# A change to a kernel

A Trainium2 kernel in raw Bass. Each change is traced through the code before it is run; then its result is given, and at the end why.

## The inputs

From the reference program:

~~~python
D_MODEL = 1024
BATCH = 1
SEQ = 512
DEPTH = 1
HEAD_DIM = 64
HEADS_PER_GROUP = 4
DILATED_GROUPS = ((128, 1), (512, 4), (2048, 16))
N_GROUPS = len(DILATED_GROUPS)
N_ATTN_HEADS = N_GROUPS * HEADS_PER_GROUP
ATTN_WIDTH = N_ATTN_HEADS * HEAD_DIM
ATTN_OUT_WIDTH = HEADS_PER_GROUP * HEAD_DIM
ROT_DIM = HEAD_DIM // 4
ROPE_THETA = 500000.0
BLOCK = 128
POOL_WINDOWS = (2, 4, 8, 16)
POOL_GROUP_WIDTH = 128
POOL_WIDTH = len(POOL_WINDOWS) * POOL_GROUP_WIDTH
N_BRANCHES = 2
IN_WIDTH = 3 * ATTN_WIDTH + POOL_WIDTH + N_BRANCHES * D_MODEL
D_FF = 2816
RMS_EPS = 1e-6
DEPTH_2 = 2
N_A_LAYERS = DEPTH_2 // 2
N_B_LAYERS = DEPTH_2 - N_A_LAYERS
RET_HEADS = 4
RET_QK_DIM = 256
RET_V_DIM = 512
RET_WIDTH = RET_HEADS * RET_V_DIM
RET_QK_WIDTH = RET_HEADS * RET_QK_DIM
RET_CHUNK = 128
ROPE_BASE = 10000.0
SB_HEADS = 8
SB_QK_DIM = 128
SB_V_DIM = 256
SB_QK_WIDTH = SB_HEADS * SB_QK_DIM
SB_WIDTH = SB_HEADS * SB_V_DIM
SB_BLOCK = 128
EPS = 1e-6
_drawn_inputs = setup_inputs
def setup_inputs(seed=0):
    out = dict(first_inputs(seed))
    for name, value in second_inputs(seed + 1).items():
        if name != "x":
            out[name + "_2"] = value
    return out
def setup_inputs(seed=0):
    import zlib
    import numpy as np
    out = dict(_drawn_inputs(seed))
    spreads = {}
    factors = {'ffn1_norm': 3.145,
     'mix_norm': 2.907,
     'pool_scale': 3.282,
     'ffn2_norm': 4.103,
     'ret_norm_post_2': 3.319,
     'kv_norm_2': 4.507,
     'sb_norm_pre_2': 4.259,
     'sb_norm_post_2': 4.973}
    for name, (base, spread) in spreads.items():
        noise = np.random.default_rng([zlib.crc32(name.encode()), seed]).standard_normal(out[name].shape)
        drawn = base * np.exp(spread * noise) if base else spread * noise
        out[name] = __import__('jax').numpy.asarray(drawn.astype(out[name].dtype))
    for name, factor in factors.items():
        out[name] = (out[name] * factor).astype(out[name].dtype)
    return out
~~~

## The kernel

This version passes the check below. Parts that the changes do not touch are left out, as marked.

~~~python
from contextlib import ExitStack, contextmanager
import numpy as np
import concourse.bass as bass
from concourse import mybir
F32 = mybir.dt.float32
F32R = mybir.dt.float32r
ALU = mybir.AluOpType
ACT = mybir.ActivationFunctionType
AX_X = mybir.AxisListType.X
P = 128
TOK = 512
D = 1024
DC = D // P
# ... lines 14 to 16 left out
SLAB = 16 * BLK
RING = 2
BANKS = 4
EPS = 1e-6
# ... lines 21 to 24 left out
KEYS = TOK + 2 * P
POOL_WINDOWS = (2, 4, 8, 16)
PAD = max(POOL_WINDOWS)
RET_HEADS, RET_KC, RET_VC = 4, 2, 4
SB_HEADS, SB_VC = 8, 2
TB = TOK // P
TRI = [TOK - P * m for m in range(TB)]
TRI_AT = [sum(TRI[:m]) for m in range(TB)]
# ... lines 33 to 35 left out
GAINS = ["ffn1_norm", "mix_norm", "ffn2_norm", "final_norm", "ret_norm_pre_2", "ret_norm_post_2",
         "kv_norm_2", "sb_norm_pre_2", "sb_norm_post_2"]
class Count:
    def __init__(self):
        self.k, self.turn, self.per = 0, None, 0
    def at(self, extra=0):
        return self.k + extra if self.turn is None else self.turn * self.per + (self.k + extra)
    def landed(self):
        first = 16 * (self.k // RING + 1)
        return first if self.turn is None else self.turn * (16 * self.per // RING) + first
    def next(self, by=1):
        self.k += by
        return self.at()
# ... lines 49 to 58 left out
def block_kernel(nc, dram, out):
    with ExitStack() as ctx:
        def sb(name, shape, dt=F32, scope=ctx):
            return scope.enter_context(nc.sbuf_tensor(name, shape, dt))
        def sem(name):
            return ctx.enter_context(nc.semaphore(name))
# ... lines 65 to 68 left out
        x_hi = sb("x_hi", [P, DC, TOK], F32R)
        x_lo = sb("x_lo", [P, DC, TOK], F32R)
        tmp = sb("tmp", [P, 6 * TOK])
        ssq = sb("ssq", [P, TOK])
        rstd = sb("rstd", [P, TOK])
        gains = sb("gains", [P, len(GAINS), DC])
        pool_scale = sb("pool_scale", [P, len(POOL_WINDOWS)])
        ident = sb("ident", [P, P])
# ... lines 77 to 93 stand in the diff
            pool_hi = sb("pool_hi", [P, 4, TOK], F32R, scope)
            pool_lo = sb("pool_lo", [P, 4, TOK], F32R, scope)
            with ExitStack() as inner:
                qk_hi = sb("qk_hi", [P, 2, N_GROUPS, TOK], F32R, inner)
                qk_lo = sb("qk_lo", [P, 2, N_GROUPS, TOK], F32R, inner)
                va_hi = sb("va_hi", [P, TB, N_GROUPS, 256], F32R, inner)
# ... lines 100 to 112 left out
        with ExitStack() as scope:
            y_ret = sb("y_ret", [P, DC, TOK], F32, scope)
# ... lines 115 to 124 left out
        with ExitStack() as scope:
            y_sb = sb("y_sb", [P, DC, TOK], F32, scope)
            kv_hi = sb("kv_hi", [P, DC, TOK], F32R, scope)
            kv_lo = sb("kv_lo", [P, DC, TOK], F32R, scope)
            skq_hi = sb("skq_hi", [P, 2, TOK], F32R, scope)
            skq_lo = sb("skq_lo", [P, 2, TOK], F32R, scope)
            sv_hi = sb("sv_hi", [P, TB, 256], F32R, scope)
            sv_lo = sb("sv_lo", [P, TB, 256], F32R, scope)
            sp_hi = sb("sp_hi", [P, TRI_COLS], F32R, scope)
            sp_lo = sb("sp_lo", [P, TRI_COLS], F32R, scope)
            s_gate = sb("s_gate", [P, SB_VC, TOK], F32, scope)
            so_hi = sb("so_hi", [P, SB_VC, TOK], F32R, scope)
            so_lo = sb("so_lo", [P, SB_VC, TOK], F32R, scope)
        acc = ctx.enter_context(nc.psum_tensor("acc", [P, BANKS, TOK], F32))
# ... lines 139 to 145 stand in the diff
        const_ready = sem("const_ready")
        w_hi_ready = sem("w_hi_ready")
        w_ready = sem("w_ready")
        seg_done = sem("seg_done")
        acc_free = sem("acc_free")
        att_full = sem("att_full")
        att_free = sem("att_free")
        fn_ready = sem("fn_ready")
        prob_ready = sem("prob_ready")
        turned = sem("turned")
        stage_ready = sem("stage_ready")
        mixed = sem("mixed")
# ... lines 158 to 163 stand in the diff
        block = ctx.enter_context(nc.Block())
        @block.sync
        def _(sp):
            n = Count()
            def fetch(src, cols=SLAB):
                sp.wait_ge(w_ready, n.at(1))
                slot = n.k % RING
                sp.dma_start(raw[:, slot, 0:cols], src).then_inc(raw_landed[slot], 16)
                n.next()
            def ffn(name):
                with loop(sp, FC // 2, (n, 2)) as i:
                    for j in range(2):
                        fetch(dram[name + "_up"][2 * i + j])
                with loop(sp, DC, (n, 2)) as i:
# ... lines 178 to 184 stand in the diff
            for i in range(2):
                fetch(dram["mix_pool"][i])
            for g in range(N_GROUPS):
                fetch(dram["mix_v"][g])
            fetch(dram["pool_w"], 4 * BLK)
# ... lines 190 to 202 left out
            with loop(sp, RET_HEADS - 1, (n, 8)) as i:
                for j in range(2, 6):
                    fetch(dram["ret_head"][i, j])
                for j in range(2):
                    fetch(dram["ret_head"][i + 1, j])
                for j in range(2):
                    fetch(dram["ret_out"][i, j])
            for j in range(2, 6):
# ... lines 211 to 218 stand in the diff
            with loop(sp, SB_HEADS // 2 - 1, (n, 8)) as i:
                for j in range(2):
                    fetch(dram["sb_g"][2 * i + (j + 1)])
                    fetch(dram["sb_out"][2 * i + j])
                    fetch(dram["sb_kq"][2 * i + (j + 2)])
# ... lines 224 to 227 left out
            for c in range(DC):
                sp.wait_ge(h_ready, c + 1)
                sp.dma_start(out[:, c, :], h[:, c, :]).then_inc(out_landed, 16)
            sp.wait_ge(out_landed, 16 * DC)
        FFN_SEGS = FC * 2 + DC * 2
        MIX_SEGS = 3 * 2 + 3 * 2 + 2 * 2 + 4 + 3 * 2 + DC * 4 + DC
        @block.gpsimd
# ... lines 235 to 241 stand in the diff
            pool.wait_ge(seg_done, 2 * FFN_SEGS + MIX_SEGS)
            for dst, name in ((rope_b, "rope_b"), (decay, "decay")):
                pool.dma_start(dst[:], dram[name]).then_inc(ret_landed, 16)
        @block.scalar
        def _(act):
            n, s, u, b = Count(), Count(), Count(), Count()
            val, turn = Count(), Count()
            def prep():
                slot = n.k % RING
                act.wait_ge(raw_landed[slot], n.landed())
                if s.k:
                    act.wait_ge(seg_done, s.at())
                nc.scalar.activation(w_hi[:, slot, :], raw[:, slot, :], ACT.Copy).then_inc(w_hi_ready, 1)
                n.next()
            def split_val(dst, src):
                act.wait_ge(val_ready, val.next())
                nc.scalar.activation(dst, src, ACT.Copy).then_inc(hi_ready, 1)
# ... lines 259 to 268 stand in the diff
                    split_val(dst[:, c, :], t(c % 4))
            def ffn():
                norm(x_hi)
                with loop(act, FC // 2, (n, 2), (s, 4), (u, 4)) as i:
                    for j in range(2):
                        prep()
                        act.wait_ge(seg_done, s.at(1))
                        nc.scalar.activation(t(j), acc[:, u.k % BANKS, :], ACT.Silu).then_inc(fn_ready, 1)
                        act.wait_ge(acc_free, u.at(BANKS + 2))
                        nc.scalar.activation(g_hi[:, 2 * i + j, :], t(2 + j), ACT.Copy).then_inc(hi_ready, 1)
                        s.next(2)
                        u.next(2)
                with loop(act, DC // 4, (n, 8), (s, 8), (u, 4)):
                    for j in range(8):
# ... lines 283 to 290 stand in the diff
                split_acc(stage_hi[:, o * TOK:(o + 1) * TOK], acc[:, u.k % BANKS, :], 1)
                s.next()
                u.next()
            def rope_done(g, o):
                b.next()
# ... lines 296 to 306 left out
            def attend(a):
                def exps(k):
# ... lines 309 to 311 left out
                    nc.scalar.activation(tmp[:, at:at + KEYS], tmp[:, at:at + KEYS], ACT.Exp,
                                         bias=neg_max[:, k:k + 1],
# ... lines 314 to 353 left out
            with loop(act, DC // 4, (n, 6), (s, 16), (u, 16), (val, 4)) as i:
                for j in range(2):
# ... lines 356 to 358 left out
                    for k in range(2):
                        prep()
                        for o in range(2):
                            act.wait_ge(seg_done, s.next())
                            nc.scalar.activation(t(4 + o), acc[:, u.k % BANKS, :], ACT.Sigmoid).then_inc(fn_ready, 1)
                            u.next()
                        split_val(m_hi[:, 4 * i + (2 * j + k), :], t(2 * k))
            with loop(act, DC // 4, (n, 2), (s, 4), (u, 4)):
                for j in range(2):
                    prep()
# ... lines 369 to 376 stand in the diff
            def ret_rope(o):
                prep()
                rope_split_b(o)
                s.next(2)
# ... lines 381 to 388 left out
            def gate(dst):
                prep()
                for o in range(2):
                    act.wait_ge(acc_free, u.next() + BANKS)
                    nc.scalar.activation(dst[:, o, :], dst[:, o, :], ACT.Silu).then_inc(fn_ready, 1)
# ... lines 394 to 421 left out
                    u.next(4)
            for o in range(2):
                ret_rope(o)
            with loop(act, RET_HEADS - 1, (n, 8), (s, 20), (u, 20), (b, RET_BANKS), (val, 2 * RET_KC + RET_VC)):
# ... lines 426 to 435 stand in the diff
                    split_acc(skq_hi[:, o, :], acc[:, u.k % BANKS, :], 1)
                    s.next()
                    u.next()
            def sb_v():
                prep()
                for o in range(2):
                    split_acc(sv_hi[:, 2 * o:2 * o + 2, :],
                              acc[:, u.k % BANKS, :].rearrange("p (k c) -> p k c", k=2), 1)
                    s.next()
                    u.next()
            z, e = tmp[:, 0:TRI_COLS], tmp[:, TRI_COLS:2 * TRI_COLS]
            def sb_soft():
                b.next(TB)
                act.wait_ge(val_ready, val.next())
                nc.scalar.activation(e, e, ACT.Exp).then_inc(act_step, 1)
                act.wait_ge(act_step, step.next())
                nc.scalar.activation(e, e, ACT.Ln, bias=1.0).then_inc(fn_ready, 1)
# ... lines 453 to 462 left out
            def sb_body(first, last):
# ... lines 464 to 468 left out
                for o in range(2):
                    act.wait_ge(acc_free, u.next() + BANKS)
                    nc.scalar.activation(s_gate[:, o, :], s_gate[:, o, :], ACT.Silu).then_inc(fn_ready, 1)
# ... lines 472 to 475 left out
                if not last:
                    sb_kq()
                sb_gated()
                if not last:
# ... lines 480 to 497 stand in the diff
                slot = n.k % RING
                dve.wait_ge(w_hi_ready, n.at(1))
                tt(w_lo[:, slot, :], raw[:, slot, :], w_hi[:, slot, :].bitcast(F32), ALU.subtract).then_inc(w_ready, 1)
                n.next()
            def link(ins):
                ins.then_inc(dve_step, 1)
                dve.wait_ge(dve_step, step.next())
            def low(dst, src, hi_part, done=op_ready):
                dve.wait_ge(hi_ready, hi.next())
                tt(dst, src, hi_part.bitcast(F32), ALU.subtract).then_inc(done, 1)
                if done is op_ready:
# ... lines 509 to 535 stand in the diff
                        dve.wait_ge(fn_ready, fn.next())
                        dve.wait_ge(seg_done, s.next(2))
# ... lines 538 to 543 stand in the diff
                    for j in range(4):
                        prep()
                        prep()
                        dve.wait_ge(seg_done, s.next(2))
# ... lines 548 to 566 stand in the diff
                settle()
                low(stage_lo[:, cols], acc[:, u.k % BANKS, :], stage_hi[:, cols])
                tt(t(o), acc[:, u.k % BANKS, :], rope_a[:, 0, :], ALU.mult).then_inc(acc_free, 1)
                s.next()
                u.next()
            def rope_done(g, o, split_after):
                dve.wait_ge(att_full, b.next())
                tt(t(2 + o), att[:, (b.k - 1) % BANKS, :], rope_a[:, 1, :], ALU.mult).then_inc(att_free, 1)
                dve.wait_ge(att_free, b.at(BANKS))
                dve.wait_ge(acc_free, u.at(BANKS - split_after))
                tt(t(o), t(o), t(2 + o), ALU.add).then_inc(val_ready, 1)
# ... lines 578 to 588 left out
            def attend(a):
# ... lines 590 to 599 left out
                def stage(k):
                    at, bank = KEYS * (k % 2), u.k + 2 * k
# ... lines 602 to 613 left out
                for k in range(UNITS):
                    if k + 2 < UNITS:
                        scores(k + 2)
                    done = step.at()
# ... lines 618 to 629 left out
            for i, window in enumerate(POOL_WINDOWS):
# ... lines 631 to 641 left out
                src, reach = rows[0], 1
                while reach < window:
                    dst = rows[2] if src is rows[1] else rows[1]
                    link(tt(dst[:, PAD:], src[:, PAD:], src[:, PAD - reach:width - reach], ALU.add))
                    src, reach = dst, 2 * reach
# ... lines 647 to 669 left out
            with loop(dve, DC // 4, (n, 6), (s, 16), (u, 16), (fn, 8), (hi, 4), (op, 4)) as i:
                for j in range(2):
# ... lines 672 to 678 left out
                    for k in range(2):
                        prep()
                        s.next(2)
                        for o in range(2):
                            dve.wait_ge(fn_ready, fn.next())
                            tt(t(2 * k + o), t(4 + o), t(2 * k + o), ALU.mult).then_inc(acc_free, 1)
                            u.next()
                        dve.wait_ge(acc_free, u.at(BANKS))
                        tt(t(2 * k), t(2 * k), t(2 * k + 1), ALU.add).then_inc(val_ready, 1)
                        low(m_lo[:, 4 * i + (2 * j + k), :], t(2 * k), m_hi[:, 4 * i + (2 * j + k), :])
            nc.vector.memset(ssq[:], 0.0).then_inc(ssq_ready, 1)
            sq.next()
            with loop(dve, DC // 4, (n, 2), (s, 4), (u, 4), (step, 4), (sq, 4)) as i:
                for j in range(2):
                    prep()
                    for o in range(2):
                        c = 4 * i + (2 * j + o)
                        dve.wait_ge(seg_done, s.next())
# ... lines 697 to 708 stand in the diff
                settle()
                x1, x2 = acc[:, u.k % BANKS, :], acc[:, (u.k + 1) % BANKS, :]
                u.next(2)
                cos, sin = rope_b[:, 0, :], rope_b[:, 1, :]
                tt(t(0), x1, cos, ALU.mult)
                tt(t(1), x2, sin, ALU.mult)
                tt(t(2), x1, sin, ALU.mult)
                tt(t(3), x2, cos, ALU.mult).then_inc(acc_free, 2)
            def rope_sums(o, since=0):
                dve.wait_ge(acc_free, u.at(BANKS - since))
                tt(t(0), t(0), t(1), ALU.subtract).then_inc(val_ready, 1)
                tt(t(2), t(2), t(3), ALU.add).then_inc(val_ready, 1)
# ... lines 721 to 740 left out
            def ret_body(head, last):
# ... lines 742 to 762 left out
                for c in range(RET_VC):
                    ins = tt(r_out[:, c, :], r_out[:, c, :], att[:, (b.k - 1) % BANKS, :], ALU.subtract)
# ... lines 765 to 770 left out
                for c in range(RET_VC):
                    dve.wait_ge(fn_ready, fn.next())
                    ins = tt(r_out[:, c, :], r_out[:, c, :], r_gate[:, c, :], ALU.mult)
# ... lines 774 to 778 left out
                dve.wait_ge(dve_step, gated)
                for c in range(RET_VC):
                    tt(r_out[:, c, :], r_out[:, c, :], rstd[:], ALU.mult).then_inc(val_ready, 1)
# ... lines 782 to 788 left out
                    rope_sums(1)
                for j in range(2):
                    prep()
                    for o in range(4):
                        c = 4 * j + o
# ... lines 794 to 799 stand in the diff
            with loop(dve, RET_HEADS - 1, (n, 8), (s, 20), (u, 20), (b, RET_BANKS), (fn, RET_VC + 1),
                      (hi, 4 + TB + RET_VC + 2 * RET_KC), (step, 2 + 3 + 1), (sq, RET_VC),
# ... lines 802 to 830 stand in the diff
                for o in range(2):
                    low(skq_lo[:, o, :], acc[:, u.k % BANKS, :], skq_hi[:, o, :], acc_free)
                    s.next()
                    u.next()
            def sb_v():
                prep()
                for o in range(2):
                    low(sv_lo[:, 2 * o:2 * o + 2, :], acc[:, u.k % BANKS, :].rearrange("p (k c) -> p k c", k=2),
                        sv_hi[:, 2 * o:2 * o + 2, :], acc_free)
                    s.next()
                    u.next()
            def sb_out(first, last):
                for c in range(first, last):
                    dve.wait_ge(seg_done, s.next())
                    tt(y_sb[:, c, :], acc[:, u.k % BANKS, :], y_sb[:, c, :], ALU.add).then_inc(acc_free, 1)
                    u.next()
# ... lines 847 to 852 left out
            def sb_body(first, last):
                prep()
                settle()
                for m in range(TB):
                    at, bank = TRI_AT[m], b.k % BANKS
# ... lines 858 to 875 left out
                for m in range(TB):
                    zm = z[:, TRI_AT[m]:TRI_AT[m] + TRI[m]]
                    dve.wait_ge(att_full, b.next())
                    tt(zm, zm, att[:, (b.k - 1) % BANKS, 0:TRI[m]], ALU.subtract).then_inc(att_free, 1)
# ... lines 880 to 882 left out
                for d in range(SB_VC):
                    dve.wait_ge(att_full, b.next())
                    dve.wait_ge(fn_ready, fn.next())
                    tt(s_gate[:, d, :], s_gate[:, d, :], att[:, (b.k - 1) % BANKS, :], ALU.mult).then_inc(att_free, 1)
                for d in range(SB_VC):
                    low(so_lo[:, d, :], s_gate[:, d, :], so_hi[:, d, :])
# ... lines 889 to 903 stand in the diff
            op, sq, prob = Count(), Count(), Count()
            staged = Count()
            mm = nc.tensor.matmul
            def slab():
                pe.wait_ge(w_ready, n.at(RING + 1))
                slot = n.k % RING
                n.next()
                return lambda i, width=BLK: (w_hi[:, slot, i * width:(i + 1) * width],
                                             w_lo[:, slot, i * width:(i + 1) * width])
            def bank():
                pe.wait_ge(acc_free, u.at(1))
                u.next()
                return acc[:, (u.k - 1) % BANKS, :]
            def side_bank():
                pe.wait_ge(att_free, b.at(1))
                b.next()
                return att[:, (b.k - 1) % BANKS, :]
            def passes(dst, still, move, first, last):
                mm(dst, still[0], move[0], start=first, stop=False)
                mm(dst, still[0], move[1], start=False, stop=False)
                return mm(dst, still[1], move[0], start=False, stop=last)
            def project(w, first_block, x, chunks=DC, wait=None):
                dst = bank()
                for c in range(chunks):
                    if wait is not None:
                        pe.wait_ge(op_ready, op.at(wait - op.k + c + 1))
                    last = passes(dst, w(first_block + c), (x[0][:, c, :], x[1][:, c, :]), c == 0, c == chunks - 1)
                last.then_inc(seg_done, 1)
            def values(x, blocks):
                w = slab()
                for k in range(TB):
                    if k % 2 == 0:
                        dst = bank()
                    for c in range(DC):
                        last = passes(dst[:, 256 * (k % 2):256 * (k % 2) + 256],
                                      (x[0][:, c, blocks[k]], x[1][:, c, blocks[k]]), w(c, 256), c == 0, c == DC - 1)
                    if k % 2:
                        last.then_inc(seg_done, 1)
            def mean_square(skip=0, mean=mean_d):
                pe.wait_ge(ssq_ready, sq.at())
                dst = side_bank()
                b.next(skip)
                mm(dst, mean[:], ssq[:], start=True, stop=True).then_inc(att_full, 1 + skip)
            x = (x_hi, x_lo)
            def pair(wait=None):
                w = slab()
                dst = bank(), bank()
                for c in range(DC):
                    if wait is not None:
                        pe.wait_ge(op_ready, wait + c + 1)
                    for o in range(2):
                        last = passes(dst[o], w(o * DC + c), (x[0][:, c, :], x[1][:, c, :]), c == 0, c == DC - 1)
                        if c == DC - 1:
                            last.then_inc(seg_done, 1)
            def ffn(adds):
                sq.next(adds)
                mean_square()
                at = op.k
                op.next(DC)
                with loop(pe, FC // 2, (n, 2), (u, 4), (op, 2)):
                    for j in range(2):
                        pair(at if j == 0 else None)
                    op.next(2)
                with loop(pe, DC // 4, (n, 8), (u, 4)):
                    for j in range(4):
                        dst = bank()
                        for half in range(2):
                            w = slab()
                            k0 = half * FC // 2
                            if j == 0:
                                pe.wait_ge(op_ready, op.at(k0 + FC // 2 - FC))
                            for k in range(FC // 2):
                                last = passes(dst, w(k), (g_hi[:, k0 + k, :], g_lo[:, k0 + k, :]),
                                              k0 + k == 0, k0 + k == FC - 1)
                            last.then_inc(seg_done, 1)
            pe.wait_ge(const_ready, 1)
            ffn(DC)
            plain = [slice(P * k, P * k + P) for k in range(TB)]
# ... lines 982 to 984 left out
            normed = op.k
# ... lines 986 to 1008 left out
            def attend(a):
# ... lines 1010 to 1028 left out
                first = u.k
# ... lines 1030 to 1086 left out
            op.next(DC)
            with loop(pe, DC // 4, (n, 2), (u, 4)):
                for j in range(2):
                    w = slab()
                    project(w, 0, (m_hi, m_lo), wait=at if j == 0 else None)
# ... lines 1092 to 1102 stand in the diff
                for m in range(TB):
                    dst = side_bank()
                    for c in range(RET_KC):
                        ins = passes(dst[:, 0:TRI[m]], (rqk_hi[:, 1, c, plain[m]], rqk_lo[:, 1, c, plain[m]]),
                                     (rqk_hi[:, 0, c, P * m:], rqk_lo[:, 0, c, P * m:]), c == 0, c == RET_KC - 1)
                    ins.then_inc(att_full, 1)
# ... lines 1109 to 1111 left out
                pe.wait_ge(op_ready, op.at())
                pe.wait_ge(acc_free, u.at(BANKS - 2))
                for c in range(RET_VC):
                    dst = side_bank()
                    for m in range(TB):
                        cols = slice(TRI_AT[m], TRI_AT[m] + TRI[m])
                        ins = passes(dst[:, P * m:], (rv_hi[:, m, P * c:P * c + P], rv_lo[:, m, P * c:P * c + P]),
                                     (rs_hi[:, cols], rs_lo[:, cols]), m == 0, m == TB - 1)
                    ins.then_inc(att_full, 1)
                pair()
                pe.wait_ge(op_ready, op.next())
                mm(side_bank(), mean_v[:], t(4), start=True, stop=True).then_inc(att_full, 1)
# ... lines 1124 to 1129 left out
                normed = op.k
                op.next(RET_VC)
                if not last:
                    op.next(2 * RET_KC)
                for j in range(2):
                    w = slab()
# ... lines 1136 to 1153 stand in the diff
                project(w, 0, kv)
                project(w, DC, x)
            def sb_out():
                pe.wait_ge(op_ready, op.at())
                w = slab()
# ... lines 1159 to 1165 stand in the diff
                pair()
                if not first:
                    sb_out()
                pe.wait_ge(op_ready, op.next())
                for m in range(TB):
                    dst = side_bank()
                    for k in range(m, TB):
# ... lines 1173 to 1175 left out
                        ins = mm(dst[:, P * (k - m):TRI[m]], still[:], sp_lo[:, cols], start=False, stop=k == TB - 1)
                    ins.then_inc(att_full, 1)
                if not last:
                    sb_kq()
                pe.wait_ge(op_ready, op.next())
                pe.wait_ge(acc_free, u.at(BANKS - 2 - (0 if first else DC) - (0 if last else 2)))
                for d in range(SB_VC):
                    dst = side_bank()
                    for m in range(TB):
                        cols = slice(TRI_AT[m], TRI_AT[m] + TRI[m])
                        ins = passes(dst[:, P * m:], (sv_hi[:, m, P * d:P * d + P], sv_lo[:, m, P * d:P * d + P]),
                                     (sp_hi[:, cols], sp_lo[:, cols]), m == 0, m == TB - 1)
                    ins.then_inc(att_full, 1)
# ... lines 1189 to 1196 stand in the diff
                    sb_body(False, False)
            sb_body(False, True)
            sb_out()
            sq.next(DC)
            mean_square()
# ... lines 1202 to 1206 left out
def lay_out(a):
# ... lines 1208 to 1241 left out
    kv, sbi, sbo = a["w_kv_2"], a["sb_w_in_2"][0], tiles(a["sb_w_out_2"][0])
# ... lines 1243 to 1251 left out
def constants():
# ... lines 1253 to 1277 left out
    first = np.arange(1, PAD + 1, dtype=f)
# ... lines 1279 to 1287 left out
def kernel(**inputs):
# ... lines 1289 to 1293 left out
    arrays, dram = {}, {}
    for name, a in laid.items():
        a = np.ascontiguousarray(a)
        arrays[f"in_{name}"] = a
        dram[name] = nc.dram_tensor(f"in_{name}", a.shape, mybir.dt.from_np(a.dtype), kind="ExternalInput").ap()
# ... lines 1299 to 1302 left out
~~~

## The check

Each version is built for the chip and then run in the instruction-level simulator with its race detector on. The run must end, and the outputs must be finite and agree with the reference within bounds. A version can fail by a data race, a semaphore race, a deadlock, NaN or inf, wrong values, a read of memory that it has not written, or a refusal by the build. The simulator fills memory that was never written with NaN and refuses most reads of bytes that still belong to an earlier tile. The race detector takes semaphore waits and drains, with what follows from them, as order. Queue order serves between TensorE's matmuls and transposes, except in the row-tile case below; on another engine it does not order a compute instruction's write after an earlier compute instruction's read, whatever the distance. It also counts as data races, when nothing orders them, two engines on one PSUM bank and 32-partition quadrant, reads included; two matmuls from different row tiles of one tiling mode into one bank and quadrant; and two Pool instructions in which different Q7 cores both read or both write the same 16 partitions, the cores being counted from each operand's start partition. A wait on an engine's compute instruction covers its earlier compute instructions. Most reads of SBUF or PSUM bytes last written under another tensor's name are refused, padding included.

## Change 1, to the kernel above

~~~diff
--- before.py
+++ after.py
@@ -77,17 +77,22 @@
         mean_d = sb("mean_d", [P, P])
         mean_v = sb("mean_v", [P, P])
         diag_neg = sb("diag_neg", [P, P])
-        signs = sb("signs", [P, 3, P])
         rot_r = sb("rot_r", [P, P], F32R)
         tri_r = sb("tri_r", [P, P], F32R)
         ones_r = sb("ones_r", [P, P], F32R)
         eps = sb("eps", [P, 1])
+        signs = tmp[:, 4 * TOK:4 * TOK + 3 * P].rearrange("p (k c) -> p k c", k=3)
         o_tok = rstd[:].rearrange("p (k d) -> p k d", d=HEAD)
         def t(i, width=TOK):
             return tmp[:, i * TOK:i * TOK + width]
         with ExitStack() as scope:
             g_hi = sb("g_hi", [P, FC, TOK], F32R, scope)
             g_lo = sb("g_lo", [P, FC, TOK], F32R, scope)
+            gsq = sb("gsq", [P, TOK], F32, scope)
+            mean_eps = sb("mean_eps", [P, P], F32, scope)
+            gain_sq = sb("gain_sq", [P, DC], F32, scope)
+            gain_ret = sb("gain_ret", [P, DC], F32, scope)
+            eps_sq = sb("eps_sq", [P, 1], F32, scope)
         with ExitStack() as scope:
             o_hi = sb("o_hi", [P, 2, TOK], F32R, scope)
             o_lo = sb("o_lo", [P, 2, TOK], F32R, scope)
@@ -139,7 +144,7 @@
         att = ctx.enter_context(nc.psum_tensor("att", [P, BANKS, TOK], F32))
         raw_landed = [sem(f"raw_landed{i}") for i in range(RING)]
         const_landed = sem("const_landed")
-        x_landed = sem("x_landed")
+        x_landed = [sem(f"x_landed{c}") for c in range(DC)]
         mix_landed = sem("mix_landed")
         ret_landed = sem("ret_landed")
         out_landed = sem("out_landed")
@@ -158,6 +163,7 @@
         val_ready = sem("val_ready")
         hi_ready = sem("hi_ready")
         op_ready = sem("op_ready")
+        sq_ready = sem("sq_ready")
         ssq_ready = sem("ssq_ready")
         dve_step = sem("dve_step")
         h_ready = sem("h_ready")
@@ -178,7 +184,7 @@
                     for j in range(2):
                         fetch(dram[name + "_down"][2 * i + j], FC // 2 * BLK)
             for c in range(DC):
-                sp.dma_start(h[:, c, :], dram["x"][:, c, :]).then_inc(x_landed, 16)
+                sp.dma_start(h[:, c, :], dram["x"][:, c, :]).then_inc(x_landed[c], 16)
             ffn("ffn1")
             for g in range(N_GROUPS):
                 fetch(dram["mix_qk"][0, g])
@@ -211,8 +217,8 @@
                 fetch(dram["ret_head"][RET_HEADS - 1, j])
             for j in range(2):
                 fetch(dram["ret_out"][RET_HEADS - 1, j])
+            fetch(dram["sb_v"][0])
             fetch(dram["sb_kq"][0])
-            fetch(dram["sb_v"][0])
             fetch(dram["sb_g"][0])
             fetch(dram["sb_kq"][1])
             fetch(dram["sb_v"][1])
@@ -235,7 +241,7 @@
         def _(pool):
             for dst, name in ((gains, "gains"), (pool_scale, "pool_scale"), (ident, "ident"), (mean_d, "mean_d"),
                               (mean_v, "mean_v"), (diag_neg, "diag_neg"), (signs, "signs")):
-                pool.dma_start(dst[:], dram[name]).then_inc(const_landed, 16)
+                pool.dma_start(dst if name == "signs" else dst[:], dram[name]).then_inc(const_landed, 16)
             pool.wait_ge(seg_done, FFN_SEGS)
             for dst, name in ((rope_a, "rope_a"), (band, "band"), (classes, "classes"), (rcount, "rcount")):
                 pool.dma_start(dst[:], dram[name]).then_inc(mix_landed, 16)
@@ -259,10 +265,14 @@
             def split_acc(dst, src, seg):
                 act.wait_ge(seg_done, s.at(seg))
                 nc.scalar.activation(dst, src, ACT.Copy).then_inc(hi_ready, 1)
-            def std_of(skip=0):
+            def std_of(skip=0, bias=eps):
                 bank = b.k % BANKS
                 act.wait_ge(att_full, b.next(1 + skip))
-                nc.scalar.activation(t(5), att[:, bank, :], ACT.Sqrt, bias=eps[:]).then_inc(fn_ready, 1)
+                nc.scalar.activation(t(5), att[:, bank, :], ACT.Sqrt, bias=bias[:]).then_inc(fn_ready, 1)
+            def square(c, src):
+                if c >= 4:
+                    act.wait_ge(ssq_ready, sq.at(c - 3))
+                nc.scalar.activation(t(c % 4), src, ACT.Square).then_inc(sq_ready, 1)
             def norm(dst):
                 std_of()
                 for c in range(DC):
@@ -283,8 +293,13 @@
                         prep()
                         s.next()
                     u.next(4)
+            sq = Count()
+            for c in range(DC):
+                act.wait_ge(x_landed[c], 16)
+                square(c, h[:, c, :])
+            sq.next(DC + 2 * (1 + DC) + 1 + DC + RET_HEADS * RET_VC + DC)
+            prep()
             act.wait_ge(const_ready, 1)
-            prep()
             ffn()
             norm(x_hi)
             def rope_split(o):
@@ -369,8 +384,10 @@
                     s.next(2)
                 u.next(4)
             ffn()
+            std_of(bias=eps_sq)
+            for c in range(DC):
+                split_val(x_hi[:, c, :], t(c % 4))
             std_of()
-            norm(x_hi)
             def rope_split_b(o):
                 for c in range(RET_KC):
                     split_val(rqk_hi[:, o, c, :], t(2 * c))
@@ -426,10 +443,19 @@
                 ret_body(False)
             ret_body(True)
             std_of()
-            std_of()
             for c in range(DC):
-                split_val(x_hi[:, c, :], t(2 * (c % 2)))
-                split_val(kv_hi[:, c, :], t(2 * (c % 2) + 1))
+                act.wait_ge(val_ready, val.next())
+                nc.scalar.activation(y_ret[:, c, :], h[:, c, :], ACT.Square).then_inc(sq_ready, 1)
+            norm(kv_hi)
+            prep()
+            for c in range(2):
+                split_val(x_hi[:, c, :], t(c % 4))
+            for k in range(TB):
+                split_acc(sv_hi[:, k, :], acc[:, u.k % BANKS, 0:256], 1)
+                s.next()
+                u.next()
+            for c in range(2, DC):
+                split_val(x_hi[:, c, :], t(c % 4))
             def sb_kq():
                 prep()
                 for o in range(2):
@@ -480,18 +506,20 @@
                     sb_v()
             act_step, step = sem("act_step"), Count()
             sb_kq()
-            sb_v()
             sb_body(True, False)
             with loop(act, SB_HEADS // 2 - 1, (n, 8), (s, 28), (u, 28), (b, 2 * (2 * TB + SB_VC)),
                       (val, 4), (step, 4)):
                 for j in range(2):
                     sb_body(False, False)
             sb_body(False, True)
+            for c in range(DC):
+                act.wait_ge(acc_free, u.next() + BANKS)
+                square(c, y_sb[:, c, :])
             std_of()
         @block.vector
         def _(dve):
             n, s, u, b = Count(), Count(), Count(), Count()
-            fn, hi, step, sq, prob, mix, op = (Count() for _ in range(7))
+            fn, hi, step, sq, prob, mix, op, squared = (Count() for _ in range(8))
             tt = nc.vector.tensor_tensor
             stt = nc.vector.scalar_tensor_tensor
             def prep():
@@ -509,27 +537,38 @@
                     op.next()
             def settle():
                 dve.wait_ge(op_ready, op.at())
-            def add_square(src, first):
+            def add_square(src, first, weight=None):
                 if first:
                     tt(ssq[:], src, src, ALU.mult).then_inc(ssq_ready, 1)
                 else:
                     dve.wait_ge(ssq_ready, sq.at())
                     link(tt(t(4), src, src, ALU.mult))
+                    if weight is not None:
+                        stt(gsq[:], t(4), weight, gsq[:], ALU.mult, ALU.add)
                     tt(ssq[:], ssq[:], t(4), ALU.add).then_inc(ssq_ready, 1)
+                sq.next()
+            def sum_square(c):
+                dve.wait_ge(sq_ready, squared.next())
+                if c == 0:
+                    nc.vector.tensor_copy(ssq[:], t(0)).then_inc(ssq_ready, 1)
+                else:
+                    dve.wait_ge(ssq_ready, sq.at())
+                    tt(ssq[:], ssq[:], t(c % 4), ALU.add).then_inc(ssq_ready, 1)
                 sq.next()
             def rstd_of(skip=0):
                 dve.wait_ge(fn_ready, fn.next())
                 nc.vector.reciprocal(rstd[:], t(5)).then_inc(att_free, 1 + skip)
                 dve.wait_ge(att_free, b.next(1 + skip) + BANKS)
-            def norm(gain, dst_hi, dst_lo):
+            def norm_chunks(gain, dst_hi, dst_lo, first=0, last=DC):
+                settle()
+                for c in range(first, last + 1):
+                    if c < last:
+                        stt(t(c % 4), h[:, c, :], gain[:, c:c + 1], rstd[:], ALU.mult, ALU.mult).then_inc(val_ready, 1)
+                    if c > first:
+                        low(dst_lo[:, c - 1, :], t((c - 1) % 4), dst_hi[:, c - 1, :])
+            def ffn(gain, final=False):
                 rstd_of()
-                for c in range(DC + 1):
-                    if c < DC:
-                        stt(t(c % 4), h[:, c, :], gains[:, gain, c:c + 1], rstd[:], ALU.mult, ALU.mult).then_inc(val_ready, 1)
-                    if c:
-                        low(dst_lo[:, c - 1, :], t((c - 1) % 4), dst_hi[:, c - 1, :])
-            def ffn(gain):
-                norm(gain, x_hi, x_lo)
+                norm_chunks(gains[:, gain, :], x_hi, x_lo)
                 with loop(dve, FC // 2, (n, 2), (s, 4), (u, 4), (fn, 2), (hi, 2), (op, 2)) as i:
                     for j in range(2):
                         prep()
@@ -538,6 +577,8 @@
                         tt(t(2 + j), t(j), acc[:, (u.k + 1) % BANKS, :], ALU.mult).then_inc(acc_free, 2)
                         u.next(2)
                         low(g_lo[:, 2 * i + j, :], t(2 + j), g_hi[:, 2 * i + j, :])
+                if final:
+                    link(nc.vector.memset(gsq[:], 0.0))
                 nc.vector.memset(ssq[:], 0.0).then_inc(ssq_ready, 1)
                 sq.next()
                 with loop(dve, DC // 4, (n, 8), (s, 8), (u, 4), (step, 4), (sq, 4)) as i:
@@ -548,19 +589,19 @@
                         stt(h[:, 4 * i + j, :], acc[:, u.k % BANKS, :], 0.5, h[:, 4 * i + j, :],
                             ALU.mult, ALU.add).then_inc(acc_free, 1)
                         dve.wait_ge(acc_free, u.next() + BANKS)
-                        add_square(h[:, 4 * i + j, :], False)
+                        add_square(h[:, 4 * i + j, :], False, gain_sq[:, bass.ds(4 * i + j, 1)] if final else None)
             nc.vector.memset(eps[:], EPS).then_inc(w_ready, RING)
+            for c in range(DC):
+                sum_square(c)
             dve.wait_ge(const_landed, 7 * 16)
             nc.vector.tensor_copy(rot_r[:], signs[:, 0, :]).then_inc(acc_free, BANKS)
             nc.vector.tensor_copy(tri_r[:], signs[:, 1, :]).then_inc(att_free, BANKS)
             nc.vector.tensor_copy(ones_r[:], signs[:, 2, :]).then_inc(const_ready, 1)
             dve.wait_ge(const_ready, 1)
-            dve.wait_ge(x_landed, 16 * DC)
-            for c in range(DC):
-                add_square(h[:, c, :], c == 0)
             prep()
             ffn(0)
-            norm(1, x_hi, x_lo)
+            rstd_of()
+            norm_chunks(gains[:, 1, :], x_hi, x_lo)
             dve.wait_ge(mix_landed, 4 * 16)
             def rope_split(o):
                 cols = slice(o * TOK, (o + 1) * TOK)
@@ -697,12 +738,19 @@
                         tt(h[:, c, :], acc[:, u.k % BANKS, :], h[:, c, :], ALU.add).then_inc(acc_free, 1)
                         dve.wait_ge(acc_free, u.next() + BANKS)
                         add_square(h[:, c, :], False)
-            ffn(2)
+            final, ret = gains[:, 3, :], gains[:, 4, :]
+            tt(gain_sq[:], final, final, ALU.mult)
+            tt(gain_ret[:], final, ret, ALU.mult)
+            nc.vector.memset(eps_sq[:], EPS * EPS)
+            link(nc.vector.tensor_scalar(mean_eps[:], mean_d[:], EPS, None, ALU.mult))
+            ffn(2, True)
+            rstd_of()
+            norm_chunks(gain_ret[:], x_hi, x_lo)
+            settle()
             rstd_of()
             for c in range(DC):
-                link(stt(h[:, c, :], h[:, c, :], gains[:, 3, c:c + 1], rstd[:], ALU.mult, ALU.mult))
-                add_square(h[:, c, :], c == 0)
-            norm(4, x_hi, x_lo)
+                ins = stt(h[:, c, :], h[:, c, :], final[:, c:c + 1], rstd[:], ALU.mult, ALU.mult)
+            link(ins)
             dve.wait_ge(ret_landed, 2 * 16)
             def rope_products(o):
                 dve.wait_ge(seg_done, s.next(2))
@@ -794,6 +842,9 @@
                         dve.wait_ge(seg_done, s.next())
                         tt(y_ret[:, c, :], acc[:, u.k % BANKS, :], y_ret[:, c, :], ALU.add).then_inc(acc_free, 1)
                         u.next()
+                        if last:
+                            dve.wait_ge(acc_free, u.at(BANKS))
+                            add_square(y_ret[:, c, :], c == 0)
             link(nc.vector.memset(y_ret[:], 0.0))
             for o in range(2):
                 ret_rope(o)
@@ -802,29 +853,26 @@
                       (op, TB + 1 + RET_VC + 2 * RET_KC)) as head:
                 ret_body(head, False)
             ret_body(RET_HEADS - 1, True)
-            def post_norm(y, gain, final):
-                dve.wait_ge(acc_free, u.at(BANKS))
-                for c in range(DC):
-                    add_square(y[:, c, :], c == 0)
+            def post_norm(y, gain, done):
                 rstd_of()
-                for c in range(DC):
-                    link(stt(t(c % 4), y[:, c, :], gains[:, gain, c:c + 1], rstd[:], ALU.mult, ALU.mult))
-                    if final:
-                        tt(h[:, c, :], h[:, c, :], t(c % 4), ALU.add).then_inc(h_ready, 1)
-                    else:
-                        link(tt(h[:, c, :], h[:, c, :], t(c % 4), ALU.add))
-                        add_square(h[:, c, :], c == 0)
-            post_norm(y_ret, 5, False)
+                for c in range(DC + 1):
+                    if c < DC:
+                        stt(t(c % 4), y[:, c, :], gains[:, gain, c:c + 1], rstd[:], ALU.mult, ALU.mult).then_inc(dve_step, 1)
+                        step.next()
+                    if c:
+                        dve.wait_ge(dve_step, step.at(-1 if c < DC else 0))
+                        tt(h[:, c - 1, :], h[:, c - 1, :], t((c - 1) % 4), ALU.add).then_inc(done, 1)
+            settle()
+            post_norm(y_ret, 5, val_ready)
             rstd_of()
-            for c in range(DC + 1):
-                if c < DC:
-                    settle()
-                    for k, gain in enumerate((7, 6)):
-                        stt(t(2 * (c % 2) + k), h[:, c, :], gains[:, gain, c:c + 1], rstd[:], ALU.mult,
-                            ALU.mult).then_inc(val_ready, 1)
-                if c:
-                    low(x_lo[:, c - 1, :], t(2 * ((c - 1) % 2)), x_hi[:, c - 1, :])
-                    low(kv_lo[:, c - 1, :], t(2 * ((c - 1) % 2) + 1), kv_hi[:, c - 1, :])
+            norm_chunks(gains[:, 6, :], kv_hi, kv_lo)
+            prep()
+            norm_chunks(gains[:, 7, :], x_hi, x_lo, 0, 2)
+            for k in range(TB):
+                low(sv_lo[:, k, :], acc[:, u.k % BANKS, 0:256], sv_hi[:, k, :], acc_free)
+                s.next()
+                u.next()
+            norm_chunks(gains[:, 7, :], x_hi, x_lo, 2)
             link(nc.vector.memset(y_sb[:], 0.0))
             def sb_kq():
                 prep()
@@ -889,15 +937,20 @@
                 if not last:
                     sb_v()
             sb_kq()
-            sb_v()
             sb_body(True, False)
             with loop(dve, SB_HEADS // 2 - 1, (n, 8), (s, 28), (u, 28), (b, 2 * (2 * TB + SB_VC)),
                       (fn, 2 * (1 + SB_VC)), (hi, 2 * (2 + SB_VC + 4)), (op, 2 * (2 + SB_VC))):
                 for j in range(2):
                     sb_body(False, False)
             sb_body(False, True)
-            sb_out(0, DC)
-            post_norm(y_sb, 8, True)
+            settle()
+            squared.next(DC)
+            for c in range(DC):
+                sb_out(c, c + 1)
+                if c:
+                    sum_square(c - 1)
+            sum_square(DC - 1)
+            post_norm(y_sb, 8, h_ready)
         @block.tensor
         def _(pe):
             n, u, b = Count(), Count(), Count()
@@ -1092,11 +1145,13 @@
                     project(w, DC, (m_hi, m_lo))
             ffn(1 + DC)
             sq.next(1 + DC)
+            pe.wait_ge(ssq_ready, sq.at())
+            dst = side_bank()
+            mm(dst, mean_d[:], gsq[:], start=True, stop=False)
+            mm(dst, mean_eps[:], ssq[:], start=False, stop=True).then_inc(att_full, 1)
             mean_square()
-            sq.next(DC)
-            mean_square()
+            normed = op.k
             op.next(DC)
-            pe.wait_ge(op_ready, op.at())
             def ret_body(last):
                 values(x, plain)
                 pe.wait_ge(op_ready, op.at())
@@ -1136,18 +1191,19 @@
                     for o in range(4):
                         project(w, 4 * o, (rv_hi, rv_lo), 4, wait=normed if j + o == 0 else None)
             for o in range(2):
-                pair()
+                pair(normed if o == 0 else None)
                 op.next(RET_KC)
-            pe.wait_ge(op_ready, op.at())
             with loop(pe, RET_HEADS - 1, (n, 8), (u, 20), (b, RET_BANKS), (op, TB + 1 + RET_VC + 2 * RET_KC),
                       (sq, RET_VC)):
                 ret_body(False)
             ret_body(True)
-            for c in range(2):
-                sq.next(DC)
-                mean_square()
-            op.next(2 * DC)
-            pe.wait_ge(op_ready, op.at())
+            sq.next(DC)
+            mean_square()
+            dst = side_bank()
+            for c in range(DC):
+                pe.wait_ge(sq_ready, DC + c + 1)
+                ins = mm(dst, mean_d[:], y_ret[:, c, :], start=c == 0, stop=c == DC - 1)
+            ins.then_inc(att_full, 1)
             kv = (kv_hi, kv_lo)
             def sb_kq():
                 w = slab()
@@ -1159,7 +1215,7 @@
                 for c in range(DC):
                     project(w, SB_VC * c, (so_hi, so_lo), SB_VC)
             def sb_body(first, last):
-                pe.wait_ge(acc_free, u.at(BANKS - 2))
+                pe.wait_ge(acc_free, u.at(BANKS - (0 if first else 2)))
                 for m in range(TB):
                     passes(side_bank()[:, 0:TRI[m]], (skq_hi[:, 0, plain[m]], skq_lo[:, 0, plain[m]]),
                            (skq_hi[:, 1, P * m:], skq_lo[:, 1, P * m:]), True, True).then_inc(att_full, 1)
@@ -1189,8 +1245,19 @@
                 if not last:
                     values(kv, plain)
                 op.next(SB_VC)
-            sb_kq()
-            values(kv, plain)
+            w = slab()
+            dst = [bank() for k in range(TB)]
+            for c in range(DC):
+                pe.wait_ge(op_ready, op.next())
+                for k in range(TB):
+                    last = passes(dst[k][:, 0:256], (kv_hi[:, c, plain[k]], kv_lo[:, c, plain[k]]), w(c, 256),
+                                  c == 0, c == DC - 1)
+                    if c == DC - 1:
+                        last.then_inc(seg_done, 1)
+            w = slab()
+            project(w, 0, kv)
+            project(w, DC, x, wait=op.k)
+            op.next(DC)
             sb_body(True, False)
             with loop(pe, SB_HEADS // 2 - 1, (n, 8), (u, 28), (b, 2 * (2 * TB + SB_VC)), (op, 2 * (2 + SB_VC))):
                 for j in range(2):
~~~

### Trace

1. The diff by hunk.
- `signs` becomes a view of `tmp` at 4*TOK, width 384. The FFN scope gains `gsq`, `mean_eps`, `gain_sq`, `gain_ret`, `eps_sq`.
- `x_landed` becomes eight semaphores; `sq_ready` is new.
- SP swaps the first `sb_v` and `sb_kq` slabs; Pool passes `signs` unsliced.
- ACT: `std_of(bias)`, `square`, opening squares, combined norm after ffn2, h² into `y_ret`, kv/x norm with the first V in between, closing squares of `y_sb`.
- DVE: `sum_square`, `norm_chunks`, weighted `add_square`, the new `post_norm`, the same new order.
- PE: two-term mean after ffn2, eight matmuls over `y_ret`, V on four banks chunk by chunk, chunk waits in place of full ones.

2. Space. Top level, taking lines 65-68 (left out) as raw, w_hi, w_lo and h: 3*16384 + 16384 + x 32768 + tmp 12288 + ssq/rstd 4096 = 114688; gains 288, pool_scale 16, four [P,P] 2048, three F32R 1536, eps 4 give 118580. FFN scope: FC is 22, so 2*45056 + 2048 + 512 + 32 + 32 + 4 = 92740. The sum, 211320, is under about 212,800 even with some padding. It fits by about 1.5 KB.

3. Does `signs` in t(4) get overwritten before it is used? The opening squares write t(0)..t(3) and `std_of` writes t(5). DVE copies all three planes after `const_landed` 112, then waits `const_ready` 1, which covers the reads. The first t(4) write comes in the ffn down loop. The name is still `tmp`.

4. Opening squares. ACT waits `x_landed[c]` 16. Square 4 rewrites t(0) after `ssq_ready` 1, from DVE's copy of t(0); square 7 after 4, from its read of t(3). DVE waits `sq_ready` c+1, and its later reads of h are ordered through ACT's DMA waits. `ssq` RAW is held by `dve.wait_ge(ssq_ready, sq.at())`. ACT's `prep` before `const_ready` needs only raw data, and `w_ready` is already 2 from the eps memset.

5. `norm_chunks` starts with `settle()`, a wait for `op_ready` 0 the first time. That is met trivially. Chunk 4 rewrites t(0), read by low(0): low(2) waits hi 3, which needs stt(2), issued after low(0), so that read is covered.

6. ffn2 algebra. With r² = 1/(mean h²+e), the second norm is h·g3·g4/sqrt(mean(g3²h²) + e·mean h² + e²). `gsq` holds the weighted sum, `mean_eps` is mean_d·EPS, the bias is `eps_sq`, and `gain_ret` is g3·g4. All terms are present.
`gsq` is zeroed under `link`; each add runs after the previous `ssq_ready` wait, and its t(4) is linked. The last `ssq_ready` covers the last gsq write. The matmuls start true then false in one bank, fp32 operands as before. `weight` is [P,1] fp32, legal as a pointer scalar, at a loop-register column.

7. Do the new FFN-scope tensors collide with `rope_b`/`decay`, whose DMAs start when the last ffn2 segment ends, while DVE still writes `gsq`? The new tensors begin 90112 B into the scope. The ret scope: y_ret 16384, rqk pair 16384, rv pair 16384, rs pair 10240, r_gate and r_out 16384, rope_b 4096, decay 8192 if [P,4,512]: 88064. Lines 115-124 are left out, but they number ten, as do these names besides y_ret. Any order of them stays under 90112. The widths are inferred from use, so some risk remains. The sb scope, at 16384+32768+8192+8192+10240+4096+8192 = 88064, is also below.
DVE writes `gain_sq` and its companions after the mix loop, whose last `seg_done` wait covers PE's mix reads.

8. After ffn2. ACT: std_of(eps_sq), eight splits, std_of. DVE: rstd_of, eight chunks, settle, rstd_of, eight stt on h. The second reciprocal overwrites `rstd` after `settle()`, which covers its readers; ACT's second t(5) write follows val waits, which cover the first reciprocal. PE waits `normed + c + 1` per chunk; `op.next(DC)` has accounted for them.

9. Ret end. `add_square(y_ret, c == 0)` follows `wait_ge(acc_free, u.at(BANKS))`, completing the sum. PE's last read of ssq precedes the rstd used earlier in that body. Its links occur only when `last`, outside the loop, so the rolled step count of 6 is untouched.

10. `post_norm`. stt4 writes t(0); the wait for stt2 before tt2 covers tt0, issued before stt2. Each tt follows a wait on its own stt. ACT's y_ret write for chunk c waits for the h add, which is after the stt that read y_ret c. PE waits `sq_ready` 9..16; ACT has raised 8 earlier. The y_sb memset aliases y_ret, and comes after `att_full`, ACT and `rstd_of`, so PE's reads are over.

11. First V. hi order on ACT: kv 0-7, x0, x1, sv 0-3, x2-7; DVE's lows match exactly. op order is kv 8 then x 8; PE takes `op.next()` for kv and `wait=op.k` for x. Four `bank()` calls take the four freed acc banks; kq's bank waits for sv low 0, which needs only PE's finished V. No cycle arises. ACT and DVE each advance s and u by 4, then 2 for kq. The loop's 28 banks stay a multiple of 4, so the shift by two is harmless. `sb_body(True)` waits u.at(BANKS), which means kq lows are done, since V now comes before kq. SP's fetch order agrees.

12. Closing squares. DVE's sq before them: 8+9+9+9+16+8 = 59; ACT's skip: 8 + (18+1+8+16+8) = 59. PE arrives at 67 for the mean. DVE's `squared` goes from 8 to 16, then waits 17. ACT waits `acc_free` for chunk c, covering all earlier DVE use of tmp. ACT's u after `sb_body` depends on lines 472-475, which are left out. There is no deadlock with DVE: acc_free precedes each sum_square by one chunk.

13. PSUM: `att` side banks keep two per norm; the V lows and splits touch different acc banks from PE's until freed. `h_ready` counts 8 for the output DMAs.

14. Weighing. No fault was found. The riskiest new access is `gsq` beside the `rope_b`/`decay` DMAs, closed by the 90112-byte offset against an 88064-byte scope; the register-indexed scalar comes next. The forecast is a pass.

Verdict before the run: it passes the check (chance of passing: 82 in 100).

### Result

The version passed the check.

## Why change 1 passed

A near version failed with a data race:

~~~text
RaceCondition: Single-core race (core 0)
READ(tmp) without proper synchronization with prior op WRITE(tmp) which is Activation instruction #630, but this READ is only synchronized with Activation instructions through #629.
Prior Instruction I-1672 : ACT Activation wait:S[acc_free]>=393 out=[dt.float32@tmp_set:[[3072, 128], [1, 512]]] in=[dt.float32@y_sb_set:[[4096, 128], [1, 512]], 0, 1, 0] func=ActivationFunctionType.Square  update:S[sq_ready]++1
Current Instruction I-4067 : DVE TensorCopy wait:S[sq_ready]>=9 out=[dt.float32@ssq_set:[[512, 128], [1, 512]]] in=[dt.float32@tmp_set:[[3072, 128], [1, 512]]]  update:S[ssq_ready]++1
~~~

From that version to this one:

~~~diff
--- before.py
+++ after.py
@@ -945,4 +945,5 @@
             sb_body(False, True)
             settle()
+            squared.next(DC)
             for c in range(DC):
                 sb_out(c, c + 1)
~~~

`sq_ready` is raised by ACT in three groups of eight: the opening squares of `h`, the squares of `h` written to `y_ret`, and the closing squares of `y_sb`. PE consumes the middle group through `pe.wait_ge(sq_ready, DC + c + 1)`, waits 9 to 16. Apart from the added line, DVE's `squared` counter advances only in `sum_square`, so it stands at 8 after the opening squares.

The line `squared.next(DC)` moves it to 16. The first closing `sum_square` then waits for 17, which only the first `y_sb` square can supply; the last waits for 24.

The near version lacks this line. Its DVE TensorCopy I-4067 has `wait:S[sq_ready]>=9`, a value the `y_ret` squares had already passed. That copy of `t(0)` into `ssq` is therefore unordered against I-1672, the ACT Square that reads `y_sb` and writes `tmp`. The message says so: the read is synchronised through Activation #629, while the write is #630.

The rule comes from the code's counts and the message: a consumer of a shared cumulative semaphore must count the increments that another engine consumes.

On a chip. No chip run of this version is shown, and a pass in the simulator leaves that open.

The trace in hindsight. Step 12 decided it: "DVE's `squared` goes from 8 to 16, then waits 17" is exactly the point that the near version breaks. Its `ssq_ready` sums also recount to 59 on both engines, and 67 for the final mean.

Step 11 is false in "needs only PE's finished V": the low part also waits `hi_ready` from ACT's split and stands behind the first two x chunks on DVE. Those do not depend on the kq matmuls, so its finding of no cycle stands. Step 13 is false in "two per norm": each printed `std_of` and `mean_square` call takes one `att` bank, and the pairs of means after ffn2 and after the retention heads take two between them. The engines' counts still agree there.

Steps 2 and 7 used inferred shapes; their sums recount to 211320 and 88064. The pass settles that the build has space and that no race was reported at `gsq`, though not the inferred layout itself. Step 12's doubt about ACT's `u` over left-out lines is settled for the check.

To carry over. When a change reuses one cumulative semaphore for several groups of increments, list all groups and check that each engine's counter skips those consumed elsewhere; here the first closing wait must be 17, not 9.
